# A change to a kernel

A Trainium2 kernel in Tile. Each change is traced through the code before it is run; then its result is given, and at the end why.

## The inputs

From the reference program:

~~~python
D_MODEL = 1024
BATCH = 1
SEQ = 512
DEPTH = 2
GRID_W = 64
CTX_LEN = 256
Q_BLOCK = 128
HEAD_DIM = 64
ROPE_BASE = 10000.0
EPS = 1e-6
D_MIX = D_MODEL
GROUP_WIDTH = D_MIX // 4
D_FF = 4 * D_MODEL
SSD_HEAD_DIM = 64
SSD_HEADS = GROUP_WIDTH // SSD_HEAD_DIM
SSD_INNER = SSD_HEADS * SSD_HEAD_DIM
SSD_GROUPS = 2
SSD_STATE = 64
SSD_CONV = 3
SSD_CHUNK = 128
SSD_CONV_CH = SSD_INNER + 2 * SSD_GROUPS * SSD_STATE
SSD_COLS = SSD_INNER + SSD_CONV_CH + 2 * SSD_HEADS
DIFF_V_DIM = HEAD_DIM
DIFF_HEADS = GROUP_WIDTH // DIFF_V_DIM
DIFF_QK_DIM = DIFF_V_DIM // 2
DIFF_WIDTH = DIFF_HEADS * DIFF_V_DIM
DIFF_COLS = 4 * DIFF_HEADS * DIFF_QK_DIM + DIFF_HEADS * DIFF_V_DIM
GQA_HEADS = GROUP_WIDTH // HEAD_DIM
GQA_KV_HEADS = GQA_HEADS // 2
GQA_COLS = (GQA_HEADS + 2 * GQA_KV_HEADS) * HEAD_DIM
MLA_V_DIM = HEAD_DIM
MLA_HEADS = GROUP_WIDTH // MLA_V_DIM
MLA_NOPE = HEAD_DIM
MLA_ROPE = HEAD_DIM // 2
MLA_Q_LORA = 3 * GROUP_WIDTH // 4
MLA_KV_LORA = GROUP_WIDTH // 2
~~~

The reference program's inputs, by name, type and shape:

~~~text
x: float32 [1, 512, 1024]
c: float32 [1, 1024]
ctx: float32 [1, 256, 1024]
c_ctx: float32 [1024]
mod_w: float32 [2, 1024, 6144]
mod_b: float32 [2, 6144]
norm1_g: float32 [2, 1024]
norm2_g: float32 [2, 1024]
w_in: float32 [2, 1024, 2408]
ssd_conv_w: float32 [2, 512, 3]
ssd_conv_b: float32 [2, 512]
ssd_dt_bias: float32 [2, 2, 4]
ssd_a_log: float32 [2, 2, 4]
ssd_d: float32 [2, 2, 4]
ssd_norm_g: float32 [2, 256]
diff_lambda: float32 [2, 4, 32]
diff_norm_g: float32 [2, 64]
gqa_q_norm: float32 [2, 64]
gqa_k_norm: float32 [2, 64]
mla_q_norm: float32 [2, 192]
mla_kv_norm: float32 [2, 128]
mla_w_uq: float32 [2, 192, 384]
mla_w_ukv: float32 [2, 128, 512]
w_out: float32 [2, 1024, 1024]
mlp_w1: float32 [2, 1024, 4096]
mlp_w2: float32 [2, 4096, 1024]
final_norm_g: float32 [1024]
~~~

## The kernel

This version passes the check below. Parts that the changes do not touch are left out, as marked.

~~~python
import math
from contextlib import ExitStack
import numpy as np
import concourse.bass as bass
import concourse.tile as tile
from concourse import mybir
from concourse.masks import make_identity
from concourse._compat import with_exitstack
F32 = mybir.dt.float32
F32R = mybir.dt.float32r
AF = mybir.ActivationFunctionType
ALU = mybir.AluOpType
AX = mybir.AxisListType
PSUM = bass.MemoryType.PSUM
DRAM = bass.MemoryType.DRAM
P = 128
D = 1024
KT = 8
NX = 512
NC = 256
NT = NX + NC
# ... lines 22 to 41 left out
T_OFF, _o = {}, 0
for _n, _c in TILES.items():
    T_OFF[_n] = _o
    _o += KT * len(_c)
T_SIZE = _o
# ... lines 47 to 51 left out
class Ctx:
    pass
class Weave:
    def __init__(self):
        self.live, self.n, self.now = [], 0, 0.0
    def add(self, gen, weight=1.0):
        self.live.append([self.now, self.n, gen, weight])
        self.n += 1
    def run(self):
        while self.live:
            self.live.sort(key=lambda e: e[:2])
            held = []
            for e in self.live:
                self.now = e[0]
                try:
                    c = next(e[2])
                except StopIteration:
                    self.live.remove(e)
                    break
                if c is not None:
                    for x in held:
                        x[0] = max(x[0], e[0])
                    e[0] += c * e[3]
                    break
# ... lines 76 to 81 stand in the diff
@with_exitstack
def hybrid_block_kernel(ctx: ExitStack, tc: tile.TileContext, a: dict, out: bass.AP, dbg=None):
    nc = tc.nc
    nc.scalar.preload_act_table_set("natural_log_exp_and_others")
# ... lines 86 to 94 stand in the diff
        return sb.tile(list(shape), dt, name=name, tag="unit", bufs=NL)
    def pair(name):
        return [unit(f"{name}h", dt=F32R), unit(f"{name}l", dt=F32R)]
    def sm(name, shape=(P, NT), dt=F32):
# ... lines 99 to 106 stand in the diff
        return sb.tile([P, n], F32, name=name, tag=f"mid{n}", bufs=bufs)
    def ps_s(name):
        return pp.tile([P, 1024], F32, name=name, tag="S", bufs=2)
    def ps_t(name):
        return pp.tile([P, 512], F32, name=name, tag="T", bufs=2)
    def ps_o(name):
        return pp.tile([P, 512], F32, name=name, tag="o", bufs=1)
    def ps_v(name):
        return pp.tile([P, 512], F32, name=name, tag="T", bufs=2)
    def ps_g(name):
        return pp.tile([P, 512], F32, name=name, tag="g", bufs=1)
    act = nc.scalar.activation
    tt = nc.vector.tensor_tensor
    ts = nc.vector.tensor_scalar
    stt = nc.vector.scalar_tensor_tensor
    gtt = nc.gpsimd.tensor_tensor
    mm = nc.tensor.matmul
    ld = nc.sync.dma_start
    def f(ap):
        return ap.bitcast(F32)
    XS = slice(0, NX)
    CS = slice(NX, NT)
    ALL = slice(0, P)
    par = const("par", [P, DEPTH * V_N + 2 * KT])
    ld(par, a["par"])
    h = []
    for k in range(KT):
        hk = unit(f"h0_{k}")
        ld(hk, a["xT"][:, k])
        h.append(hk)
    ident = const("ident", [P, P])
    make_identity(nc, ident)
    ones = const("ones", [P, P])
# ... lines 140 to 143 left out
    tt(out=sel, in0=ident[:, 0:2], in1=ident[:, 32:34], op=ALU.add)
    tt(out=sel, in0=sel, in1=ident[:, 64:66], op=ALU.add)
    tt(out=sel, in0=sel, in1=ident[:, 96:98], op=ALU.add)
# ... lines 147 to 149 left out
    act(cden, cden, AF.Exp, scale=-1.0)
    ts(cden, cden, 1.0, None, op0=ALU.add)
# ... lines 152 to 154 left out
    tt(out=sil[:, :, 0:2], in0=cc.rearrange("p (k s) -> p k s", s=2), in1=cden.rearrange("p (k s) -> p k s", s=2),
       op=ALU.mult)
# ... lines 157 to 177 left out
        tt(out=modT[:, 0, c : c + 4], in0=pq[:, 0:8].rearrange("p (k s) -> p k s", s=2),
           in1=col4(lay[0].v, V_MODB + c), op=ALU.add)
# ... lines 180 to 188 left out
    def mod_block(l, c):
        L = lay[l]
        n = 2 if l + 1 < DEPTH or c < MG1 else 1
        m = tiny(f"ma{l}_{c}", 4)
        for i in range(2):
            w = sb.tile([P, 512], F32, name=f"mv{l}_{c}_{i}", tag="wr", bufs=NWR)
            half = slice(512 * i, 512 * i + 512)
            ld(w, a["modw"][l, c, :, half])
# ... lines 197 to 199 left out
        stt(out=L.mod[:, c, 0:n], in0=m[:, 0:n], scalar=col(L.v, V_MODB + c), in1=m[:, 2 : 2 + n], op0=ALU.add, op1=ALU.add)
    def mod_gain(l, which, k0, k1):
        L = lay[l]
        off, voff = (MSC1, V_N1) if which == 1 else (MSC2, V_N2)
        key = f"gs{l}_{which}"
        if not hasattr(L, key):
            setattr(L, key, const(key, [P, KT, 2]))
        g = getattr(L, key)
        n = 2 if which == 1 or l + 1 < DEPTH else 1
        stt(out=g[:, k0:k1, 0:n], in0=L.mod[:, off + k0 : off + k1, 0:n], scalar=1.0,
            in1=L.v[:, voff + k0 : voff + k1].unsqueeze(2).to_broadcast([P, k1 - k0, n]), op0=ALU.add, op1=ALU.mult)
        return g
    def rstd(name, srcs, parts, r):
        for i, s in enumerate(parts):
            ps = ps_t(f"{name}_ms{i}")[:, 0 : s.stop - s.start]
            for j, (x, w) in enumerate(srcs):
                mm(ps, w, x[:, s], start=j == 0, stop=j == len(srcs) - 1)
            yield HOP
            yield from rstd_of(f"{name}_q{i}", ps, r, s)
    def rstd_of(name, ps, r, s):
        q = sm(name)
        act(r[:, s], ps, AF.Ln, bias=epsT)
        act(r[:, s], r[:, s], AF.Exp, scale=-0.5)
        act(q[:, s], r[:, s], AF.Square, scale=math.sqrt(0.5))
# ... lines 224 to 233 stand in the diff
        out = []
        for i, x in enumerate(src):
            n = x.shape[1]
# ... lines 237 to 243 stand in the diff
        n = len(w)
        for k in range(n):
            r = w[k][0].shape[0]
            for wi, xi in ((0, 0), (0, 1), (1, 0)):
                for o, t in outs:
                    mm(o, w[k][wi], xs[k][xi][0:r, t], start=k == 0 and wi == 0 and xi == 0, stop=k == n - 1 and wi == 1)
            yield sum(t.stop - t.start for _, t in outs) * 3 / 2400.0
    def big_gemm(name, w, xs, toks, evac, m=P):
        ps = ps_s(name)
        b = toks[0].start
        yield from gemm([(ps[0:m, t.start - b : t.stop - b], t) for t in toks], w, xs)
        evac(ps[0:m, 0 : toks[-1].stop - b], slice(b, toks[-1].stop))
    def side_gemm(name, w, xs, toks, evac, m=P):
        for i, t in enumerate(toks):
            ps = ps_g(f"{name}_{i}")
            yield from gemm([(ps[0:m, 0 : t.stop - t.start], t)], w, xs)
            evac(ps[0:m, 0 : t.stop - t.start], t)
    def ahead(jobs):
        jobs = list(jobs)
        nxt = jobs[0][0]()
        for i, (_, use) in enumerate(jobs):
            cur = nxt
            if i + 1 < len(jobs):
                nxt = jobs[i + 1][0]()
            yield from use(cur)
    def norm_stats(name, acc, s):
        r = sm(f"{name}_r")
        run(rstd(name, [(acc, ones)], [s], r))
        return r
    def norm_apply(name, rb, h, gain, shift, si, s, xn, ks=range(KT)):
        n = s.stop - s.start
        for k in ks:
            t = sm(f"{name}_t{k}")
            hi, lo = xn[k][0][:, s], xn[k][1][:, s]
# ... lines 278 to 290 left out
        act(t, t, AF.Exp, scale=-1.0)
        act(t, t, AF.Ln, bias=1.0)
        act(t, t, AF.Exp, scale=-1.0)
# ... lines 294 to 297 left out
        for ps, s in zip(psq, (XS, CS)):
# ... lines 299 to 317 left out
    ts(neg, tri, 1.0, 1e30, op0=ALU.subtract, op1=ALU.mult)
# ... lines 319 to 331 left out
    for l in range(DEPTH):
        L = lay[l]
        L.lam_init = 0.8 - 0.6 * math.exp(-0.3 * l)
        L.dg = const(f"dg{l}", [P, 1])
        ts(L.dg, col(L.v, V_DIFFG), 1.0 - L.lam_init, None, op0=ALU.mult)
        L.gq = const(f"gq{l}", [P, 2])
        ts(L.gq, L.v[:, V_GQA : V_GQA + 2], 0.125, None, op0=ALU.mult)
        L.an = const(f"an{l}", [P, 8])
        act(L.an, L.v[:, V_AL : V_AL + 8], AF.Exp)
        ts(L.an, L.an, -1.0, None, op0=ALU.mult)
        L.ds = const(f"ds{l}", [P, 2])
        tt(out=L.ds, in0=L.v[:, V_DS : V_DS + 2], in1=L.v[:, V_DS + 2 : V_DS + 4], op=ALU.add)
        lp = L.v[:, V_LAM : V_LAM + 128].rearrange("p (u v c) -> p u v c", u=2, v=2)
        lpr = mid(f"lpr{l}", 64, 1).rearrange("p (u c) -> p u c", u=2)
        tt(out=lpr, in0=lp[:, :, 0], in1=lp[:, :, 1], op=ALU.mult)
        ls = tiny(f"ls{l}", 2)
        nc.vector.tensor_reduce(out=ls, in_=lpr, axis=AX.X, op=ALU.add)
        act(ls, ls, AF.Exp)
        L.nlam = const(f"nlam{l}", [P, 1])
        tt(out=L.nlam, in0=ls[:, 1:2], in1=ls[:, 0:1], op=ALU.subtract)
        ts(L.nlam, L.nlam, -L.lam_init, None, op0=ALU.add)
    def rope32(x, rows, name):
        sh = sm(name)
        nc.vector.stream_shuffle(sh[rows, XS], x[rows, XS], HALF_SWAP)
        tt(out=x[rows, XS], in0=x[rows, XS], in1=C32[rows], op=ALU.mult)
        yield HOP
        gtt(out=sh[rows, XS], in0=sh[rows, XS], in1=S32[rows], op=ALU.mult)
        yield HOP
        tt(out=x[rows, XS], in0=x[rows, XS], in1=sh[rows, XS], op=ALU.add)
    hd = dp.tile([KT, P, NX], F32, name="hd", tag="hd", bufs=1)
    def mixers(l, xn, yd, h, ys):
        L = lay[l]
        full = l < DEPTH - 1
        TQ = 6 if full else 4
        NQ = NT if full else NX
        BOTH = [XS, CS]
        QT = BOTH if full else [XS]
        raw = {}
        done = set()
# ... lines 371 to 377 stand in the diff
                    raw[name] = unit(f"{name}{l}")
                act(raw[name][0 : ps.shape[0], s], ps, AF.Copy, scale=scale)
            return evac
        def proj(name, toks, evac, how, after=None):
            def use(w):
                yield from how(f"p{name}{l}", w, xn, toks, evac, len(TILES[name]))
                if after:
                    wv.add(after(), W_P)
            return (lambda: win(name), use)
        def v_jobs():
            L.dv = [unit(f"dv{l}_{i}", (P, 3, 256)) for i in range(2)]
            L.gv = unit(f"gv{l}", (P, 6, P))
            vps = []
            def use(w, q):
                if q == 0:
                    big = [ps_s(f"pv{l}_{i}") for i in range(2)]
                    vps.extend([big[0][:, 0:384], big[0][:, 512:896], big[1][:, 0:384], big[1][:, 512:896],
                                ps_t(f"pva{l}")[:, 0:384], ps_t(f"pvb{l}")[:, 0:384]])
                for kk in range(2):
                    k = 2 * q + kk
                    for t in range(6):
                        for wi, xi in ((0, 0), (1, 0), (0, 1)):
                            mm(vps[t], xn[k][xi][:, P * t : P * t + P], w[kk][wi],
                               start=k == 0 and wi == 0 and xi == 0, stop=k == KT - 1 and xi == 1)
                        yield 0.49
                if q == 3:
                    for t in range(6):
                        act(L.dv[t // 3][:, t % 3], vps[t][:, 0:256], AF.Copy)
                        nc.vector.tensor_copy(L.gv[:, t], vps[t][:, 256:384])
            return [(lambda q=q: weights(f"wv{l}_{q}", a["wv"][l, :, q], 384), lambda w, q=q: use(w, q)) for q in range(4)]
# ... lines 408 to 426 left out
        def scores(name, passes, t):
            u = Unit()
            u.name, u.t = name, t
            u.k0, u.n = (0, NT) if t < 4 else (NX, NC)
            u.ps = ps_s(f"{name}_s")
            cuts = [(0, 512), (512, 768)] if u.n == NT else [(0, 256)]
            for i, (q, k) in enumerate(passes):
                for b, e_ in cuts:
                    mm(u.ps[:, b:e_], q[:, P * t : P * t + P], k[:, u.k0 + b : u.k0 + e_], start=i == 0, stop=i == len(passes) - 1)
            return u
        def maxed(u):
            u.m = tiny(f"{u.name}_m", 3)
            nc.vector.tensor_reduce(out=u.m[:, 0:1], in_=u.ps[:, 0 : u.n], axis=AX.X, op=ALU.max, negate=True)
        def exped(u):
            u.p = pt(f"{u.name}_p")[:, 0 : u.n]
            act(u.p, u.ps[:, 0 : u.n], AF.Exp, bias=u.m[:, 0:1], accum_out=u.m[:, 1:2])
        def inverse(u):
            u.r = u.m[:, 2:3]
            nc.vector.reciprocal(u.r, u.m[:, 1:2])
# ... lines 446 to 462 left out
        def attend(begin, rest, middle, vcols, store, s_cost):
            us = []
            todo = [(t, hh) for t in range(TQ) for hh in range(2)]
            for i in range(len(todo) + 2):
                if 1 <= i <= len(todo):
                    middle(us[i - 1])
                if i < len(todo):
                    us.append(begin(*todo[i]))
                    yield s_cost * us[i].n
                    rest(us[i])
                if 1 <= i <= len(todo):
                    transposed(us[i - 1])
                    yield us[i - 1].n * 0.00085
                if i >= 2 and i % 2 == 1:
                    store(us[i - 2].t, pv(us[i - 3 : i - 1], vcols))
                    yield us[i - 2].n * 0.0032
        def finish(i, yo):
            ld(yd[i, :, 0:NQ], yo[:, 0:NQ])
            yield HOP_D
            done.add(f"y{i}")
        def diff_attn(j):
            while ("d", j) not in done:
                yield None
            yo = unit(f"yo{l}_{j}")
            def begin(t, hh):
                a, b = [scores(f"d{l}_{j}_{t}_{hh}_{m}", [(dst["dq", j, hh, m], dst["dk", j, hh, m])], t) for m in range(2)]
                a.b = b
                maxed(a)
                return a
            def rest(a):
                b, n = a.b, a.n
                exped(a)
                maxed(b)
                exped(b)
                inverse(a)
                gtt(out=a.p, in0=a.p, in1=a.r.to_broadcast([P, n]), op=ALU.mult)
            def middle(a):
                b = a.b
                inverse(b)
                ts(b.r, b.r, L.nlam, None, op0=ALU.mult)
                stt(out=a.p, in0=b.p, scalar=b.r, in1=a.p, op0=ALU.mult, op1=ALU.add)
            def vcols(hh, kt):
                return L.dv[kt // 3][:, kt % 3, 64 * (2 * j + hh) : 64 * (2 * j + hh) + 64]
# ... lines 506 to 511 stand in the diff
                yield HOP
                yield from rstd(f"dn{l}_{j}", [(q, B64)], QT, r)
# ... lines 514 to 537 stand in the diff
            for i, (m, x) in enumerate(xs_):
                q = sm(f"{name}_s{i}")
                act(q[0:m, 0:n], x[0:m, 0:n], AF.Square, scale=count ** -0.5)
                sqs.append((q[0:m], w[0:m]))
            yield HOP
# ... lines 543 to 549 stand in the diff
            for i in range(2):
                ld(L.r64[i], a["rope"][:, 2 + i])
            C64, S64 = L.r64
            yield from gnorm(f"gkn{l}", [(P, x)], B2, 64, [col(L.v, V_GK)], BOTH)
            sw = sm(f"gsw{l}")
            yield HOP
            act(sw[0:64, XS], x[64:128, XS], AF.Copy)
            nc.vector.tensor_copy(sw[64:128, XS], x[0:64, XS])
            tt(out=x[:, XS], in0=x[:, XS], in1=C64, op=ALU.mult)
            yield HOP
            gtt(out=sw[:, XS], in0=sw[:, XS], in1=S64, op=ALU.mult)
            yield HOP
            tt(out=x[0:64, XS], in0=x[0:64, XS], in1=sw[0:64, XS], op=ALU.subtract)
            tt(out=x[64:128, XS], in0=x[64:128, XS], in1=sw[64:128, XS], op=ALU.add)
            yield HOP
            hl = pair(f"hlgk{l}")
            split(hl[0], hl[1], x)
            yield HOP
            for g in range(2):
# ... lines 569 to 581 stand in the diff
            yield from gnorm(f"gqn{l}", [(P, qa), (P, qb)], B32, 64, [L.gq[:, 0:1], L.gq[:, 1:2]], QT)
            yield HOP
            t1, t2 = sm(f"gt1{l}"), sm(f"gt2{l}")
            gtt(out=t1[:, XS], in0=qa[:, XS], in1=S64, op=ALU.mult)
            gtt(out=t2[:, XS], in0=qb[:, XS], in1=S64, op=ALU.mult)
            tt(out=qa[:, XS], in0=qa[:, XS], in1=C64, op=ALU.mult)
            tt(out=qb[:, XS], in0=qb[:, XS], in1=C64, op=ALU.mult)
            yield HOP
            tt(out=qa[:, XS], in0=qa[:, XS], in1=t2[:, XS], op=ALU.subtract)
            tt(out=qb[:, XS], in0=qb[:, XS], in1=t1[:, XS], op=ALU.add)
            yield HOP
            hls = []
            for i, x in enumerate((qa, qb)):
                hl = pair(f"hlgq{l}_{i}")
                split(hl[0][:, 0:NQ], hl[1][:, 0:NQ], x[:, 0:NQ])
                hls.append(hl)
# ... lines 598 to 606 stand in the diff
            yield from gnorm(f"kvn{l}", [(P, ckv)], ones, P, [col(L.v, V_KVG)], BOTH)
            yield HOP
            kvn = pair(f"kvh{l}")
            split(kvn[0], kvn[1], ckv)
            xm = ((P, cq0), (64, cqx))
            yield from gnorm(f"cqn{l}", xm, ones, 192, [col(L.v, V_QG), col(L.v, V_QG + 1)], QT)
            cqn = []
            for i, (m, x) in enumerate(xm):
                hl = pair(f"cqh{l}_{i}")
                split(hl[0][0:m, 0:NQ], hl[1][0:m, 0:NQ], x[0:m, 0:NQ])
                cqn.append(hl)
            yield HOP
            yield from rope32(cqx, slice(64, 96), f"rk{l}")
# ... lines 620 to 625 stand in the diff
                ld(wu[0:m], a["wuq"][l, P * k : P * k + m])
                wus.append(sb.tile([P, 2, 384], F32R, name=f"wus{l}_{k}", tag="ws", bufs=NWS))
                split(wus[k][0:m, 0], wus[k][0:m, 1], wu[0:m])
            wk = sb.tile([P, 512], F32, name=f"wk{l}", tag="wr", bufs=NWR)
            ld(wk, a["wukv"][l])
            wks = sb.tile([P, 2, 512], F32R, name=f"wks{l}", tag="ws", bufs=NWS)
            split(wks[:, 0], wks[:, 1], wk)
            mv = [unit(f"mv{l}_{i}", (P, 3, 256)) for i in range(2)]
            L.mv = mv
            for t in range(6):
                po = ps_g(f"pmv{l}_{t}")
                for i, (wi, xi) in enumerate(((0, 0), (1, 0), (0, 1))):
                    mm(po[:, 0:256], kvn[xi][:, P * t : P * t + P], wks[:, wi, 256:512], start=i == 0, stop=i == 2)
                act(mv[t // 3][:, t % 3], po[:, 0:256], AF.Copy)
                yield 0.4
            def wsl(o, n):
                return [tuple(wus[k][0:m, i, o : o + n] for i in range(2)) for k, m in ((0, P), (1, 64))]
            msc = 96.0 ** -0.5
            qr = sm(f"qr{l}")
            def ev(ps, s):
                act(qr[:, s], ps, AF.Copy, scale=msc)
            yield from side_gemm(f"pqr{l}", wsl(256, P), cqn, QT, ev)
            yield HOP
            yield from rope32(qr, ALL, f"rq{l}")
            yield HOP
            qrh = pair(f"qrh{l}")
            split(qrh[0][:, 0:NQ], qrh[1][:, 0:NQ], qr[:, 0:NQ])
            yield HOP
            for j in range(2):
                qs = [pair(f"mq{l}_{2 * j + hh}") for hh in range(2)]
                ks = [pair(f"mk{l}_{2 * j + hh}") for hh in range(2)]
                def evq(ps, s):
                    for hh in range(2):
                        src = ps[64 * hh : 64 * hh + 64]
                        hi, lo = qs[hh][0][0:64, s], qs[hh][1][0:64, s]
                        act(hi, src, AF.Copy, scale=msc)
                        stt(out=lo, in0=src, scalar=msc, in1=f(hi), op0=ALU.mult, op1=ALU.subtract)
                def evk(ps, s):
                    for hh in range(2):
                        split(ks[hh][0][0:64, s], ks[hh][1][0:64, s], ps[64 * hh : 64 * hh + 64])
                yield from side_gemm(f"pqn{l}_{j}", wsl(P * j, P), cqn, QT, evq)
                yield from side_gemm(f"pkn{l}_{j}", [(wks[:, 0, P * j : P * j + P], wks[:, 1, P * j : P * j + P])], [kvn], BOTH, evk)
                for hh in range(2):
# ... lines 669 to 679 stand in the diff
            pd = ps_o(f"pdt{l}")
            for t in range(6):
                nc.tensor.transpose(pd[:, 8 * t : 8 * t + 8], raw["cqx"][96:104, P * t : P * t + P], ident[96:104, 96:104])
            dts = mid(f"dts{l}", 48, 7)
            e = mid(f"dte{l}", 48, 7)
            z = mid(f"dtz{l}", 48, 7)
            z2 = mid(f"dtq{l}", 48, 7)
            tt(out=dts.rearrange("p (d t h) -> p t d h", d=2, t=6),
               in0=pd[:, 0:48].rearrange("p (t d h) -> p t d h", t=6, d=2),
               in1=L.v[:, V_DTB : V_DTB + 8].rearrange("p (d h) -> p d h", d=2).unsqueeze(1).to_broadcast([P, 6, 2, 4]),
               op=ALU.add)
            yield HOP
            ts(z, dts, -1.0, None, op0=ALU.mult)
            tt(out=z, in0=z, in1=dts, op=ALU.min)
            act(e, z, AF.Exp)
            ts(z, e, 2.0, None, op0=ALU.add)
            nc.vector.reciprocal(z, z)
            tt(out=z, in0=z, in1=e, op=ALU.mult)
            tt(out=z2, in0=z, in1=z, op=ALU.mult)
            ts(e, z2, 1.0 / 15, 1.0 / 13, op0=ALU.mult, op1=ALU.add)
            for n in (11, 9, 7, 5, 3, 1):
                tt(out=e, in0=e, in1=z2, op=ALU.mult)
                ts(e, e, 1.0 / n, None, op0=ALU.add)
            tt(out=e, in0=e, in1=z, op=ALU.mult)
            ts(dts, dts, 0.0, None, op0=ALU.max)
            stt(out=dts, in0=e, scalar=2.0, in1=dts, op0=ALU.mult, op1=ALU.add)
            da = mid(f"da{l}", 48, 7)
            tt(out=v4(da), in0=v4(dts),
               in1=L.an.rearrange("p (d h) -> p d h", d=2).unsqueeze(2).to_broadcast([P, 2, 6, 4]), op=ALU.mult)
            yield HOP
# ... lines 710 to 721 left out
            act(dec, acs[:, 48:96], AF.Exp)
            nb = mid(f"nb{l}", 48, 7)
            ts(nb, dts, 1e-37, None, op0=ALU.max)
            act(nb, nb, AF.Ln)
            tt(out=nb, in0=nb, in1=acs[:, 0:48], op=ALU.subtract)
            S.da, S.wst, S.dec, S.nb = v4(da), v4(wst), v4(dec), v4(nb)
        def conv(name, i):
            def evac(ps, s):
                if name not in raw:
                    raw[name] = unit(f"cv{name}{l}")
                dst_ = raw[name][:, s]
                subs = [(0, NX), (NX, NT)] if s.stop - s.start == NT else [(0, s.stop - s.start)]
                for b, e_ in subs:
                    act(dst_[:, b:e_], ps[:, b:e_], AF.Identity, scale=col(L.v, V_CONVW + 3 * i + 1),
                        bias=col(L.v, V_CONVB + i))
                    stt(out=dst_[:, b + 1 : e_], in0=ps[:, b : e_ - 1], scalar=col(L.v, V_CONVW + 3 * i),
                        in1=dst_[:, b + 1 : e_], op0=ALU.mult, op1=ALU.add)
                    stt(out=dst_[:, b : e_ - 1], in0=ps[:, b + 1 : e_], scalar=col(L.v, V_CONVW + 3 * i + 2),
                        in1=dst_[:, b : e_ - 1], op0=ALU.mult, op1=ALU.add)
                t = sm(f"sg{name}{l}_{s.start}")[:, s]
                ts(t, dst_, -80.0, None, op0=ALU.max)
                sigmoid_of(t)
                gtt(out=dst_, in0=dst_, in1=t, op=ALU.mult)
            return evac
        def silu_z(name):
            def evac(ps, s):
                if name not in raw:
                    raw[name] = unit(f"sz{name}{l}")
                t = sm(f"zt{name}{l}_{s.start}")[:, s]
                ts(t, ps, -80.0, None, op0=ALU.max)
                sigmoid_of(t)
# ... lines 753 to 759 stand in the diff
            S.btm = unit(f"btm{l}", (P, 6, P))
            for t in range(6):
                tp = ps_o(f"tp{l}_{t}")
                for i in range(2):
                    nc.tensor.transpose(tp[:, P * i : P * i + P], xs_[i][:, P * t : P * t + P], ident)
                nc.tensor.transpose(tp[:, 256:384], bm[:, P * t : P * t + P], ident)
                act(S.xtm[t // 3][:, t % 3], tp[:, 0:256], AF.Copy)
                nc.vector.tensor_copy(S.btm[:, t], tp[:, 256:384])
            yield 2.0
            S.cd = [unit(f"cd{l}_{g}") for g in range(2)]
            for g in range(2):
                nc.vector.tensor_copy(S.cd[g][0:64, 0:NQ], cmx[64 * g : 64 * g + 64, 0:NQ])
                act(S.cd[g][64:128, 0:NQ], cmx[64 * g : 64 * g + 64, 0:NQ], AF.Copy)
            st = [unit(f"st{l}_{i}", (P, 3, 256)) for i in range(2)]
            for t in (4, 5, 0, 3, 1, 2):
                xw = sd(f"xw{l}_{t}", (P, 2, 4, 64))
                xv = S.xtm[t // 3][:, t % 3].rearrange("p (h c) -> p h c", h=4)
                for d in range(2):
                    gtt(out=xw[:, d], in0=xv, in1=S.wst[:, d, t].unsqueeze(2).to_broadcast([P, 4, 64]), op=ALU.mult)
                po = ps_o(f"pst{l}_{t}")
                for g in range(2):
                    for d in range(2):
                        mm(po[64 * d : 64 * d + 64, P * g : P * g + P], S.btm[:, t, 64 * g : 64 * g + 64],
                           xw[:, d, 2 * g : 2 * g + 2].rearrange("p h c -> p (h c)"), start=True, stop=True)
                act(st[t // 3][:, t % 3], po[:, 0:256], AF.Copy)
                yield 0.6
            S.hs = [unit(f"hs{l}_{i}", (P, 3, 256)) for i in range(2)]
            hs = lambda c: S.hs[c // 3][:, c % 3]
            for d, order in enumerate(((4, 5, 0, 1, 2, 3), (5, 4, 3, 2, 1, 0))):
# ... lines 789 to 807 left out
        def ssd_chunk(t):
# ... lines 809 to 839 left out
            yield HOP
            py = ps_o(f"py{l}_{t}")
            for j in range(2):
                o = py[:, P * j : P * j + P]
                for hh in range(2):
                    hd_ = 2 * j + hh
                    mm(o[64 * hh : 64 * hh + 64], xtm[:, 64 * hd_ : 64 * hd_ + 64], e_[0][:, hd_], start=True, stop=False)
                for hh in range(2):
                    hd_ = 2 * j + hh
                    mm(o[64 * hh : 64 * hh + 64], hs[:, 64 * hd_ : 64 * hd_ + 64], ea[:, hd_], start=False, stop=True)
                stt(out=xs_[j][:, tk], in0=xs_[j][:, tk], scalar=L.ds[:, j : j + 1], in1=o, op0=ALU.mult, op1=ALU.add)
            yield 1.3
        def ready(j):
            if ("dk", j, 1, 1) in dst and ("dq", j, 1, 1) in dst:
                done.add(("d", j))
        def dproj(n, how):
            toks = BOTH if n[:2] == "dk" else QT
            def after():
                yield from diff_prep(n[:2], int(n[2]))
                yield HOP_D
                ready(int(n[2]))
            return proj(n, toks, keep(n, 1.0 if n[:2] == "dk" else 32.0 ** -0.5), how, after)
        def setter(flag, fn=None, hop=HOP):
            def after():
                if fn:
                    yield from fn()
                yield hop
                done.add(flag)
            return after
        def gproj(n, how=side_gemm):
            toks = BOTH if n in ("cqx", "b", "xs0", "xs1", "gk", "ckv") else QT
# ... lines 871 to 877 stand in the diff
            if l == 0:
                for c in range(MG1, MG2):
                    yield c
        def support():
            if full:
                jobs = v_jobs() + [dproj("dk0", big_gemm), dproj("dq0", big_gemm), dproj("dk1", side_gemm), dproj("dq1", side_gemm)]
            else:
                jobs = [dproj("dq0", big_gemm), dproj("dq1", big_gemm)] + v_jobs() + [dproj("dk0", side_gemm), dproj("dk1", side_gemm)]
            jobs += [gproj(n) for n in ("gk", "ga", "gb", "cqx", "b", "xs0", "xs1", "c", "z0", "z1", "cq0", "ckv")]
            yield from ahead(jobs)
            while "mla" not in done:
                yield None
# ... lines 890 to 903 stand in the diff
                yield W_M
            done.add("mods")
        def split_y(i, y):
            ys[i] = pair(f"ys{l}_{i}")
            split(ys[i][0][:, 0:NQ], ys[i][1][:, 0:NQ], y[:, 0:NQ])
        def out1():
            while not done >= {f"y{i}" for i in range(6)} | {"support", "mods"}:
                yield None
            for k in range(KT):
                hk = unit(f"h{l + 1}_{k}")
                ld(hk[:, 0:NQ], a["xT"][:, k, 0:NQ] if l == 0 else hd[k])
                h.append(hk)
            for k in range(6):
                y32 = sm(f"y32{l}_{k}")
                ld(y32[:, 0:NQ], yd[k, :, 0:NQ])
                split_y(k, y32)
                yield HOP
            si, s = parts(full)[0]
# ... lines 922 to 928 stand in the diff
        def evac(ps, s):
            stt(out=h[k][:, s], in0=ps, scalar=L.mod[:, mg + k, si : si + 1], in1=h[k][:, s], op0=ALU.mult, op1=ALU.add)
        return evac
    def parts(full):
        return [(0, XS), (1, CS)] if full else [(0, slice(0, 256)), (0, slice(256, 512))]
    for l in range(DEPTH):
        L = lay[l]
        full = l < DEPTH - 1
        NQ = NT if full else NX
        toks = [XS, CS] if full else [XS]
        if l:
            for k in range(KT):
                ld(hd[k], h[k][:, XS])
        if dbg:
            dbg(f"xn{l}", [f(x) for x2 in xn for x in x2])
        yd = dp.tile([KT, P, NT], F32, name=f"yd{l}", tag=f"yd{l}", bufs=1)
        h, ys = [], {}
        mixers(l, xn, yd, h, ys)
        gain2 = mod_gain(l, 2, 0, KT)
        acc = sm(f"acc1_{l}")
        xn2 = [pair(f"xm{l}_{k}") for k in range(KT)]
        def out_done(k, si, s):
            squares(f"sq1_{l}_{k}_{s.start}", acc, k, h[k], s)
            if k == KT - 1:
                norm_part(f"n2_{l}_{s.start}", h, acc, gain2, L.mod[:, MSH2 : MSH2 + 8], si, s, xn2)
        def out2_jobs(si, s):
            def use(w, k4):
                for k in range(k4, k4 + 4):
                    c = k - k4
                    yield from big_gemm(f"pq{l}_{k}", [w[c], w[4 + c]], [ys[6], ys[7]], [s], residual(L, h, k, si, MG1))
                    out_done(k, si, s)
            return [(lambda k4=k4: weights(f"wq{l}_{k4}", [a["wout2"][l, i, :, P * k4 : P * k4 + 512] for i in range(2)], P),
# ... lines 961 to 977 left out
        at = {}
        def up_jobs(g, ss):
            def use(w, i):
                def evac(ps, s):
# ... lines 982 to 985 left out
                    hi, lo = at[g, i][0][:, s], at[g, i][1][:, s]
# ... lines 987 to 994 left out
        def down_jobs(g, si, ss, last=None):
# ... lines 996 to 1026 left out
        jobs = []
# ... lines 1028 to 1038 left out
def _axial(rot_dim):
    f4 = np.float32
    rows = NX // 64
# ... lines 1042 to 1057 left out
def _layout(i):
# ... lines 1059 to 1080 left out
    win, wv, modw, wout, w1, w2, wuq, wukv = [], [], [], [], [], [], [], []
# ... lines 1082 to 1110 left out
~~~

## The check

Each version is built for the chip and then run in the instruction-level simulator with its race detector on. The run must end, and the outputs must be finite and agree with the reference within bounds. A version can fail by a data race, a semaphore race, a deadlock, NaN or inf, wrong values, a read of memory that it has not written, or a refusal by the build. The simulator fills memory that was never written with NaN and refuses most reads of bytes that still belong to an earlier tile. Tile gives a tile its slot at its first write; tiles of one tag take their slots in the order in which the code first writes them, while other ready work may be reordered; a deadlock over slots is found when the kernel is built.

## Change 1, to the kernel above

~~~diff
--- before.py
+++ after.py
@@ -76,6 +76,9 @@
                 held.append(e)
             else:
                 raise RuntimeError("weave: no track can go on")
+def scaled(gen, w):
+    for c in gen:
+        yield c if c is None else c * w
 def run(gen):
     for c in gen:
         assert c is not None
@@ -86,9 +89,13 @@
     sb = ctx.enter_context(tc.tile_pool(name="sb", bufs=1))
     pp = ctx.enter_context(tc.tile_pool(name="pp", bufs=1, space=PSUM))
     dp = ctx.enter_context(tc.tile_pool(name="dp", bufs=1, space=DRAM))
-    NL, NSM, NP, NWR, NWS, NSD = 43, 4, 6, 6, 4, 3
+    NL, NSM, NP, NWR, NWS, NSD = 43, 4, 5, 6, 4, 3
     HOP, HOP_D = 1.4, 4.0
-    W_A, W_P, W_M, W_O = 1.6, 1.0, 8.0, 1.0
+    W_P, W_M, W_O, W_S = 1.0, 8.0, 3.0, 1.0
+    W_X = 2.0
+    G_AFTER, S_AFTER = "diff0", "diff1"
+    W_D0, W_G0, W_L0 = 1.6, 1.6, 1.6
+    W_D1, W_G1, W_L1 = 1.6, 1.6, 1.6
     def const(name, shape, dt=F32):
         return sb.tile(shape, dt, name=name, tag=name, bufs=1)
     def unit(name, shape=(P, NT), dt=F32):
@@ -99,8 +106,8 @@
         return sb.tile(list(shape), dt, name=name, tag="sm", bufs=NSM)
     def sd(name, shape):
         return sb.tile(list(shape), F32, name=name, tag="sd", bufs=NSD)
-    def pt(name, shape=(P, NT), dt=F32):
-        return sb.tile(list(shape), dt, name=name, tag="pt", bufs=NP)
+    def pt(name, shape=(P, NT)):
+        return sb.tile(list(shape), F32, name=name, tag="pt", bufs=NP)
     def tiny(name, n):
         return sb.tile([P, n], F32, name=name, tag="tiny", bufs=24)
     def mid(name, n, bufs):
@@ -224,10 +231,10 @@
         yield HOP
         stt(out=q[:, s], in0=ps, scalar=EPS, in1=q[:, s], op0=ALU.add, op1=ALU.mult)
         stt(out=r[:, s], in0=q[:, s], scalar=1.5, in1=r[:, s], op0=ALU.subtract, op1=ALU.mult, reverse0=True)
-    def split(hi, lo, src):
+    def split(hi, lo, src, sub=tt):
         act(hi, src, AF.Copy)
-        tt(out=lo, in0=src, in1=f(hi), op=ALU.subtract)
-    def weights(name, src, m):
+        sub(out=lo, in0=src, in1=f(hi), op=ALU.subtract)
+    def weights(name, src, m, sub=tt):
         if not isinstance(src, list):
             n = src.shape[1] // 2
             src = [src[:, 0:n], src[:, n : 2 * n]]
@@ -237,7 +244,7 @@
             w = sb.tile([P, n], F32, name=f"{name}_{i}", tag="wr", bufs=NWR)
             ld(w, x)
             s = sb.tile([P, 2, n], F32R, name=f"{name}s{i}", tag="ws", bufs=NWS)
-            split(s[:, 0], s[:, 1], w)
+            split(s[:, 0], s[:, 1], w, sub)
             out += [(s[:, 0, k * m : k * m + m], s[:, 1, k * m : k * m + m]) for k in range(n // m)]
         return out
     def gemm(outs, w, xs):
@@ -371,7 +378,7 @@
         wv = Weave()
         def win(name):
             m = len(TILES[name])
-            return weights(f"w{name}{l}", a["win"][l, :, T_OFF[name] : T_OFF[name] + KT * m], m)
+            return weights(f"w{name}{l}", a["win"][l, :, T_OFF[name] : T_OFF[name] + KT * m], m, gtt)
         def keep(name, scale=1.0):
             def evac(ps, s):
                 if name not in raw:
@@ -506,6 +513,7 @@
             def store(t, o):
                 nc.vector.tensor_copy(yo[:, P * t : P * t + P], o)
             yield from attend(begin, rest, middle, vcols, store, 0.00084)
+            done.add(f"diff{j}")
             def post():
                 q, r = sm(f"dsq{l}_{j}"), sm(f"dr{l}_{j}")
                 act(q[:, 0:NQ], yo[:, 0:NQ], AF.Square, scale=0.125)
@@ -514,24 +522,84 @@
                 stt(out=yo[:, 0:NQ], in0=yo[:, 0:NQ], scalar=L.dg, in1=r[:, 0:NQ], op0=ALU.mult, op1=ALU.mult)
                 yield from finish(2 + j, yo)
             wv.add(post(), W_P)
-        def plain_attn(name, j, jobs, vcols, kout, flag, s_cost):
-            while flag not in done:
+        def row_max(name, j, ops, rows):
+            mc = tiny(f"{name}mc{l}_{j}", 12)
+            for t in range(TQ):
+                for hh in range(2):
+                    u = scores(f"x{name}{l}_{j}_{t}_{hh}", [ops[hh]], t)
+                    nc.vector.tensor_reduce(out=mc[:, 2 * t + hh : 2 * t + hh + 1], in_=u.ps[:, 0 : u.n], axis=AX.X, op=ALU.max,
+                                            negate=True)
+                    yield 0.00042 * u.n
+            yield HOP
+            mr = sm(f"{name}mr{l}_{j}", dt=F32R)
+            for i, s in enumerate(QT):
+                pr = ps_g(f"{name}pm{l}_{j}_{i}")
+                for t in range(s.start // P, s.stop // P):
+                    mm(pr[0:2, P * t - s.start : P * t - s.start + P], mc[:, 2 * t : 2 * t + 2], ident, start=True, stop=True)
+                act(mr[0:2, s], pr[0:2, 0 : s.stop - s.start], AF.Copy)
+            yield HOP
+            for hh in range(2):
+                ld(f(rows[hh][:, 0:NQ]), f(mr[hh : hh + 1, 0:NQ]))
+            yield HOP_D
+            done.add((f"{name}max", j))
+        def keyed_attn(name, j, passes, vcols, kout):
+            while (f"{name}max", j) not in done:
                 yield None
             yo = unit(f"y{name}{l}_{j}")
-            def begin(t, hh):
-                u = scores(f"{name}{l}_{j}_{t}_{hh}", jobs()[2 * j + hh], t)
-                maxed(u)
-                return u
-            def middle(u):
-                inverse(u)
-                ts(u.p, u.p, u.r, None, op0=ALU.mult)
-            def store(t, o):
-                act(yo[:, P * t : P * t + P], o, AF.Copy)
-            yield from attend(begin, exped, middle, lambda hh, kt: vcols(2 * j + hh, kt), store, s_cost)
-            if kout == 4:
-                wv.add(finish(kout + j, yo), W_P)
-            else:
-                split_y(kout + j, yo)
+            steps = []
+            for s in QT:
+                kts = range(6) if s == XS else range(4, 6)
+                b = Ctx()
+                b.s, b.n = s, s.stop - s.start
+                steps += [(b, kt, i == 0, i == len(kts) - 1) for i, kt in enumerate(kts)]
+            left = [len(QT)]
+            ps_ = {}
+            def post(b):
+                yield HOP
+                pz = ps_g(f"z{name}{l}_{j}_{b.s.start}")
+                for hh in range(2):
+                    mm(pz[64 * hh : 64 * hh + 64, 0 : b.n], ones[:, 0:64], b.acc[:, hh], start=True, stop=True)
+                yield HOP
+                rc = sm(f"rc{name}{l}_{j}_{b.s.start}")
+                nc.vector.reciprocal(rc[:, 0 : b.n], pz[:, 0 : b.n])
+                tt(out=yo[:, b.s], in0=b.o[:, 0 : b.n], in1=rc[:, 0 : b.n], op=ALU.mult)
+                left[0] -= 1
+                if left[0] == 0:
+                    if kout == 4:
+                        yield from finish(kout + j, yo)
+                    else:
+                        split_y(kout + j, yo)
+                        done.add(f"y{kout + j}")
+            for i in range(len(steps) + 2):
+                if i < len(steps):
+                    b, kt, first, last = steps[i]
+                    ps = ps_s(f"{name}{l}_{j}_{i}_s")
+                    for hh in range(2):
+                        jobs = passes(hh)
+                        for c, (k, q) in enumerate(jobs):
+                            mm(ps[:, 512 * hh : 512 * hh + b.n], k[:, P * kt : P * kt + P], q[:, b.s], start=c == 0,
+                               stop=c == len(jobs) - 1)
+                    yield 2 * len(jobs) * b.n / 2400
+                    p = pt(f"{name}{l}_{j}_{i}_p", (P, 2, b.n))
+                    act(p, ps.rearrange("p (h n) -> p h n", h=2)[:, :, 0 : b.n], AF.Exp)
+                    if not first:
+                        if ps_[i - 1] is b.p0:
+                            b.acc = pt(f"{name}{l}_{j}_{i}_a", (P, 2, b.n))
+                            gtt(out=b.acc, in0=b.p0, in1=p, op=ALU.add)
+                        else:
+                            gtt(out=b.acc, in0=b.acc, in1=p, op=ALU.add)
+                    else:
+                        b.p0 = p
+                    ps_[i] = p
+                if i >= 2:
+                    b, kt, first, last = steps[i - 2]
+                    if first:
+                        b.o = ps_v(f"{name}{l}_{j}_{i}_o")
+                    for hh in range(2):
+                        mm(b.o[64 * hh : 64 * hh + 64, 0 : b.n], vcols(2 * j + hh, kt), ps_[i - 2][:, hh], start=first, stop=last)
+                    yield b.n * 0.00175
+                    if last:
+                        wv.add(post(b), W_P)
         def gnorm(name, xs_, w, count, gains, parts):
             n = parts[-1].stop
             sqs, r = [], sm(f"{name}_r")
@@ -543,7 +611,7 @@
             yield from rstd(name, sqs, parts, r)
             for (m, x), g in zip(xs_, gains):
                 stt(out=x[0:m, 0:n], in0=x[0:m, 0:n], scalar=g[0:m], in1=r[0:m, 0:n], op0=ALU.mult, op1=ALU.mult)
-        gks, gqs = [], []
+        gks, gqs, gqm = [], [], []
         def gqa_k():
             x = raw["gk"]
             L.r64 = [unit(f"r64{l}_{i}", (P, NX)) for i in range(2)]
@@ -569,13 +637,14 @@
                 ss = []
                 for i in range(2):
                     s = unit(f"gks{l}_{g}_{i}", dt=F32R)
-                    for b in range(4):
+                    for b in range(4 - 2 * i):
                         r0 = 64 * (b % 2) + 32 * g
                         ld(f(s[32 * b : 32 * b + 32]), f(hl[i][r0 : r0 + 32]))
                     ss.append(s)
+                nc.gpsimd.memset(f(ss[1][64:65]), 1.0)
                 gks.append(ss)
         def gqa_q():
-            while "gk" not in done:
+            while not {"gk", G_AFTER} <= done:
                 yield None
             qa, qb = raw["ga"], raw["gb"]
             C64, S64 = L.r64
@@ -598,9 +667,19 @@
             yield HOP
             for hd_ in range(4):
                 s = unit(f"gqs{l}_{hd_}", dt=F32R)
+                m = unit(f"gqm{l}_{hd_}", dt=F32R)
                 for b in range(4):
                     ld(f(s[32 * b : 32 * b + 32, 0:NQ]), f(hls[b % 2][b // 2][32 * hd_ : 32 * hd_ + 32, 0:NQ]))
+                for b in range(2):
+                    ld(f(m[32 * b : 32 * b + 32, 0:NQ]), f(hls[b][0][32 * hd_ : 32 * hd_ + 32, 0:NQ]))
                 gqs.append(s)
+                gqm.append(m)
+        def gqa_q2():
+            yield from gqa_q()
+            yield HOP_D
+            for j in range(2):
+                wv.add(row_max("g", j, [(gqs[i], gks[i // 2][0]) for i in (2 * j, 2 * j + 1)],
+                               [gqm[i][64:65] for i in (2 * j, 2 * j + 1)]), W_X)
         mjobs, mst = [], {}
         def mla_prep():
             cqx, cq0, ckv = raw["cqx"], raw["cq0"], raw["ckv"]
@@ -620,6 +699,7 @@
             yield HOP
             krh = pair(f"krh{l}")
             split(krh[0][64:96], krh[1][64:96], cqx[64:96, :])
+            nc.gpsimd.memset(f(krh[0][96:97]), 1.0)
             wus = []
             for k, m in ((0, P), (1, 64)):
                 wu = sb.tile([P, 384], F32, name=f"wu{l}_{k}", tag="wr", bufs=NWR)
@@ -669,11 +749,11 @@
                     hd_ = 2 * j + hh
                     for i in range(2):
                         ld(f(qs[hh][i][64:96, 0:NQ]), f(qrh[i][32 * hd_ : 32 * hd_ + 32, 0:NQ]))
-                        ld(f(ks[hh][i][64:96]), f(krh[i][64:96]))
-                    q, k = qs[hh], ks[hh]
-                    mjobs.append([(q[0][0:96], k[0][0:96]), (q[0][0:96], k[1][0:96]), (q[1][0:96], k[0][0:96])])
+                        ld(f(ks[hh][i][64 : 97 - i]), f(krh[i][64 : 97 - i]))
+                    mjobs.append((qs[hh], ks[hh]))
                 yield HOP_D
-                done.add(("m", j))
+                wv.add(row_max("m", j, [(mjobs[i][0][0][0:96], mjobs[i][1][0][0:96]) for i in (2 * j, 2 * j + 1)],
+                               [mjobs[i][0][0][96:97] for i in (2 * j, 2 * j + 1)]), W_X)
         v4 = lambda ap: ap.rearrange("p (d t h) -> p d t h", d=2, t=6)
         S = Ctx()
         def ssd_dt():
@@ -753,7 +833,7 @@
                 tt(out=raw[name][:, s], in0=ps, in1=t, op=ALU.mult)
             return evac
         def ssd_track():
-            while not {"ssd", "dt"} <= done:
+            while not {"ssd", "dt", S_AFTER} <= done:
                 yield None
             xs_, bm, cmx = [raw["xs0"], raw["xs1"]], raw["b"], raw["c"]
             S.xtm = [unit(f"xtm{l}_{i}", (P, 3, 256)) for i in range(2)]
@@ -871,7 +951,7 @@
             ev = {"b": lambda: conv("b", 2), "c": lambda: conv("c", 3), "xs0": lambda: conv("xs0", 0),
                   "xs1": lambda: conv("xs1", 1), "z0": lambda: silu_z("z0"), "z1": lambda: silu_z("z1")}.get(
                       n, lambda: keep(n))()
-            after = {"cqx": setter("dt", ssd_dt), "gk": setter("gk", gqa_k), "gb": setter("g", gqa_q, HOP_D),
+            after = {"cqx": setter("dt", ssd_dt), "gk": setter("gk", gqa_k), "gb": setter("g", gqa_q2, HOP_D),
                      "c": setter("ssd"), "z1": setter("z"), "ckv": setter("mla")}.get(n)
             return proj(n, toks, ev, how, after)
         def modjobs():
@@ -890,14 +970,19 @@
             yield from mla_prep()
             done.add("support")
         def attn():
+            wd, wg, wl = (W_D0, W_G0, W_L0) if l == 0 else (W_D1, W_G1, W_L1)
             for j in range(2):
-                yield from diff_attn(j)
+                yield from scaled(diff_attn(j), wd)
             for j in range(2):
-                yield from plain_attn("g", j, lambda: [[(gqs[i], gks[i // 2][0]), (gqs[i], gks[i // 2][1])] for i in range(4)],
-                                      lambda hh, kt: L.gv[:, kt, 64 * (hh // 2) : 64 * (hh // 2) + 64], 4, "g", 0.00084)
+                yield from scaled(keyed_attn(
+                    "g", j, lambda hh: [(gks[j][0], gqs[2 * j + hh]), (gks[j][1][0:65], gqm[2 * j + hh][0:65])],
+                    lambda hd_, kt: L.gv[:, kt, 64 * (hd_ // 2) : 64 * (hd_ // 2) + 64], 4), wg)
             for j in range(2):
-                yield from plain_attn("m", j, lambda: mjobs,
-                                      lambda hh, kt: L.mv[kt // 3][:, kt % 3, 64 * hh : 64 * hh + 64], 6, ("m", j), 0.00126)
+                def mla_passes(hh):
+                    q, k = mjobs[2 * j + hh]
+                    return [(k[0][0:97], q[0][0:97]), (k[1][0:96], q[0][0:96]), (k[0][0:96], q[1][0:96])]
+                yield from scaled(keyed_attn(
+                    "m", j, mla_passes, lambda hd_, kt: L.mv[kt // 3][:, kt % 3, 64 * hd_ : 64 * hd_ + 64], 6), wl)
         def mods():
             for c in modjobs():
                 mod_block(l, c)
@@ -922,7 +1007,7 @@
             yield from ahead([(lambda k=k: weights(f"wo{l}_{k}", a["wout"][l, k, :, 0 : 6 * P], P),
                                lambda w, k=k: side_gemm(f"po{l}_{k}", w, ys, [s], residual(L, h, k, si, MG1)))
                               for k in range(KT)])
-        for gen, w in ((attn(), W_A), (support(), 1.0), (ssd_track(), 1.0), (mods(), 1.0), (out1(), W_O)):
+        for gen, w in ((attn(), 1.0), (support(), 1.0), (ssd_track(), W_S), (mods(), 1.0), (out1(), W_O)):
             wv.add(gen, w)
         wv.run()
     def residual(L, h, k, si, mg):
~~~

### Trace

1. The hunks in order.
- Weave: `scaled` multiplies yielded costs.
- Constants: NP goes from 6 to 5, with new weights, `G_AFTER = "diff0"` and `S_AFTER = "diff1"`.
- `pt`: loses its dtype.
- `split`, `weights`, `win`: the subtraction moves to `gtt` for the projection weights (tags `wr`, `ws`).
- `diff_attn`: adds flag `diff{j}`.
- `plain_attn` becomes `row_max` (tags tiny, S, sm, g) and `keyed_attn` (unit, S, pt, T, g, sm).
- `gqa_k`: block loop 4 - 2i, plus a ones row 64.
- `gqa_q`: new gate, four more `gqm` unit tiles, then two `row_max` tracks.
- MLA: ones row 96, `row_max` tracks.
- `ssd_track`: new gate.
- `attn`: new passes and scaling.
- Track weights change.

2. Does the gpsimd subtraction touch PSUM? In `weights` the source is `w`, the `wr` SBUF tile, and both outputs are `ws`. All are SBUF, so the rule that GpSimd has no PSUM port is met. In `keyed_attn`, `gtt` takes `b.p0`, `p` and `b.acc`, all from `pt`. That closes.

3. Do the GQA rows match? `gqs` block b is `hls[b % 2][b // 2]`: qa hi, qb hi, qa lo, qb lo. `gks[0]` blocks read rows 64(b%2)+32g: first half, second half, repeated. The first pass gives kh·(qh+ql). `gks[1]` holds two lo blocks in rows 0:64 and 1.0 in row 64; `gqm` holds qa hi and qb hi in 0:64, and row 64 comes from `ld(f(rows[hh][:, 0:NQ]), ...)`. The second pass gives kl·qh minus the maximum. Every one of the 65 rows is written. In `gks[1]`, rows above 65 are never written and never read.

4. MLA: `krh[0][96:97]` is 1.0 and `ld(f(ks[hh][i][64 : 97 - i]), ...)` carries it for i=0 only. `q[0][0:97]` has row 96 from `row_max`. The hi·hi pass uses 97 rows, the others 96. Closed.

5. Maximum row: `mc` holds 12 columns, 2t+hh for t up to 5. The matmul with `ident` turns `mc[:, 2t:2t+2]` into rows 0:2 at columns P*t - s.start; XS covers t 0..3, CS t 4..5. The maximum leaves out the lo K part (for MLA the lo q part too), a small difference, and the same row enters the numerator and the sum, so the ratio holds.

6. Softmax sum: with i counting steps, XS has kt 0..5 and CS kt 4,5. At the second step `ps_[i - 1] is b.p0` makes the accumulator; later steps add. `pz` sums 128 partitions for each head into 64 rows. `b.o` halves lie on partitions 0:64 and 64:128, different quadrants, so their start flags do not clear each other. Closed.

7. Slots of `pt` at the block change (i=7): the previous `acc`, the new `acc`, and p for steps 5, 6, 7. That is five, equal to NP. Step 8 reuses the slot of p5. It holds with none to spare.

8. Space: `pt` goes from 6·3072 = 18432 to 5·4096 = 20480 bytes, and tiny grows from 4 to 12 floats. Unit 43·3072 = 132096, sm 12288, wr 12288 and ws 16384 are known, but the constants stand in lines left out, so the total cannot be formed.

9. Unit slots when `gqa_q` runs in layer 0. Times from the yields: the v jobs take 48·0.49 = 23.5 and a full projection 768·8·3/2400 = 7.7. So dk0 and dq0 end near 39, gk near 62, gb near 77, cqx near 85, b near 93. One diff head pair costs 1.6·(7168·0.00169 + 3584·0.0032), about 38. With prep and HOP_D, diff0 runs from about 48 to 86 and diff1 to about 124. The gate lets `gqa_q` start near 86; its gnorm and hops put the stacking near 97.

10. Live unit tiles there:
- xn, 8 pairs: 16, needed until ckv.
- `dst` of j=1, keyed by kind, hh and m: 8. The body of `diff_prep` is left out; eight is inferred from the keys.
- `dv` 2, `gv` 1, the diff1 `yo` 1.
- `gks` 4.
- `raw["cqx"]` and `raw["b"]`: 2.
- `hls` 4, read by the loads of the last head.

That is 38. The loop then takes gqs, gqm alternately. gqs3 is the seventh, making 45 against NL = 43. Without `gqm` the total was 42.

11. Does exceeding 43 alone stop the build? Not necessarily. Other ready work may pass a stalled unit write; diff1 itself needs only S, T, pt and tiny slots, and when it ends its 8 `dst` tiles come free. For the gks loads near 75 a similar excess is met in that benign way. So the question is whether diff1 can still finish.

12. `row_max` answers that. After one HOP_D, near 101, `wv.add(row_max("g", j, ...), W_X)` starts both tracks while diff1 goes on to about 124. Each calls `scores(...)`, which takes `ps_s`, tag S with two slots, and writes `mc` in tag tiny. The j=1 track reads `gqs[3]` at t=0, hh=1. Its S tile is written in code order ahead of diff1's remaining S tiles. That write waits for gqs3; gqs3 waits for a unit slot; the slots that could come free are `dst`, `dv` and `yo` of diff1, whose last reads follow S tiles standing behind the j=1 score. `hls` cannot free, since the head 3 loads read it. xn needs ckv, whose path must first write xs0 and later unit tiles behind gqs3. That is a closed cycle.

13. Was the old code exposed? `gqa_q` then ended at `gqs.append(s)` and took no S or tiny slot, so diff1 could always drain. The coupling is new.

14. A second tight place: `ps_v` shares tag T (2) with `ps_t` of `rstd`. The previous `b.o` stays until `rc` (sm) is written in `post`, while the next `b.o` is live. An MLA gnorm holding sm tiles in that window asks for a third T tile and its `r` may precede `rc` in sm order. This is possible rather than certain.

15. Later MLA stage: mjobs 16, GQA 12, ssd raws and states up to about 15 are also near 43, and `row_max("m")` again takes S tiles inside the gqa attention. Same shape of hazard.

16. Weighing: arithmetic, operand placement and written rows close. The leading fault is the slot cycle among tags unit and S in step 12, found at build. It rests on an inferred `dst` count and on weave times, with a margin of two slots; if it does not occur, the version probably passes. The forecast is a deadlock, with real uncertainty.

Verdict before the run: it deadlocks (chance of passing: 45 in 100).

### Result

The version deadlocked.

~~~text
DeadlockException: Deadlock detected!
Tile d0_1_0_0_0_t0_1957 (needed by I-1958, InstMatmult from kernel.py::459) is waiting for a slot of tag 'T' of pool 'pp' (bufs=2); all of that tag's slots are held by dn0_0_ms0_1939, gqn0_ms0_1936.
Tile gqn0_q0_1980 (needed by I-1983, InstActivation from kernel.py::230) is waiting for a slot of tag 'sm' of pool 'sb' (bufs=4); all of that tag's slots are held by dsq0_0_1883, gqn0_r_1878, gqn0_s0_1879, gqn0_s1_1881.
Tile d0_1_1_1_0_s_2068 (needed by I-2069, InstMatmult from kernel.py::442) is waiting for a slot of tag 'S' of pool 'pp' (bufs=2); all of that tag's slots are held by d0_1_1_0_0_s_1994, d0_1_1_0_1_s_1997.
Tile wc0s0_2348 (needed by I-2349, InstActivation from kernel.py::235) is waiting for a slot of tag 'ws' of pool 'sb' (bufs=4); all of that tag's slots are held by wxs00s0_1842, wxs00s1_1847, wxs10s0_2129, wxs10s1_2134.
Tile wz00_0_2574 (needed by I-2575, InstDMACopy from kernel.py::245) is waiting for a slot of tag 'wr' of pool 'sb' (bufs=6); all of that tag's slots are held by mv0_28_0_2187, mv0_28_1_2191, mv0_29_0_2416, mv0_29_1_2420, wc0_0_2346, wc0_1_2351.
Tile pxs00_1_2231 (needed by I-2232, InstMatmult from kernel.py::256) is waiting for a slot of tag 'g' of pool 'pp' (bufs=1); all of that tag's slots are held by pxs00_0_2137.
If the tiles on a line above must be live at the same time, raise bufs= for their tag or give some of them another tag.
  line 1192, in kernel: with tile.TileContext(nc) as tc:
~~~

## Trying a fix

The `sm` line closes the cycle. `dsq0_0_1883`, `gqn0_r_1878`, `gqn0_s0_1879` and `gqn0_s1_1881` hold all four slots, so `gqn0_q0_1980` cannot be written. The squares free only after the second part's matmul, which needs a `T` slot. `dn0_0_ms0_1939` and `gqn0_ms0_1936` hold both and each waits for a `q`. `G_AFTER = "diff0"` set this off: `gqa_q` starts beside the `post` of diff0, and two norms need more than four `sm` tiles. A repair must let one norm through at a time, in `gnorm` and in `post`. Step 12's cycle stands behind it: stacking before `diff1` likely needs 46 units against 43. Stacking must wait for `diff1`, and the SSD units for the `mla` flag, when `xn` is no longer needed.

~~~diff
--- before.py
+++ after.py
@@ -94,5 +94,5 @@
     W_P, W_M, W_O, W_S = 1.0, 8.0, 3.0, 1.0
     W_X = 2.0
-    G_AFTER, S_AFTER = "diff0", "diff1"
+    G_AFTER, S_AFTER = "diff0", "mla"
     W_D0, W_G0, W_L0 = 1.6, 1.6, 1.6
     W_D1, W_G1, W_L1 = 1.6, 1.6, 1.6
@@ -516,4 +516,7 @@
             done.add(f"diff{j}")
             def post():
+                while "norm" in done:
+                    yield None
+                done.add("norm")
                 q, r = sm(f"dsq{l}_{j}"), sm(f"dr{l}_{j}")
                 act(q[:, 0:NQ], yo[:, 0:NQ], AF.Square, scale=0.125)
@@ -521,4 +524,5 @@
                 yield from rstd(f"dn{l}_{j}", [(q, B64)], QT, r)
                 stt(out=yo[:, 0:NQ], in0=yo[:, 0:NQ], scalar=L.dg, in1=r[:, 0:NQ], op0=ALU.mult, op1=ALU.mult)
+                done.discard("norm")
                 yield from finish(2 + j, yo)
             wv.add(post(), W_P)
@@ -603,4 +607,7 @@
         def gnorm(name, xs_, w, count, gains, parts):
             n = parts[-1].stop
+            while "norm" in done:
+                yield None
+            done.add("norm")
             sqs, r = [], sm(f"{name}_r")
             for i, (m, x) in enumerate(xs_):
@@ -612,4 +619,5 @@
             for (m, x), g in zip(xs_, gains):
                 stt(out=x[0:m, 0:n], in0=x[0:m, 0:n], scalar=g[0:m], in1=r[0:m, 0:n], op0=ALU.mult, op1=ALU.mult)
+            done.discard("norm")
         gks, gqs, gqm = [], [], []
         def gqa_k():
@@ -667,4 +675,6 @@
             yield HOP
             for hd_ in range(4):
+                while "diff1" not in done:
+                    yield None
                 s = unit(f"gqs{l}_{hd_}", dt=F32R)
                 m = unit(f"gqm{l}_{hd_}", dt=F32R)
~~~

One norm holds at most two squares, `r` and one `q`, so four `sm` slots let it finish, and its holder yields only costs. Stacking after `diff1` puts every diff1 score ahead of `row_max` in tag S and leaves about 41 units. The new risk is the MLA stage: the later SSD start and eight stacked tiles per pair come close to 43 while the second GQA pair runs, and counts resting on left-out lines may be off. No arithmetic changes. Chance of passing: 50 in 100.

The patched version passed the check.

The pass confirms the three gates together, not each alone; the patched version was not run on a chip. By the code, the `norm` flag alone removes the reported cycle. The waits for `diff1` and `mla` answer no wait that the message names, and may add more order than needed: the counts of 46 and about 41 units rest on a guess at the left-out `diff_prep`, and overlap is given up. "A repair must" is too strong: separate starts would also do. `dn0_0_ms0` first lacks `dr0_0`, not "a `q`". Other `sm` tiles, such as `t1`, `t2`, `sw`, `qr`, `mr` and `rc`, stay outside the flag, so four slots are enough for one norm only if those tiles can free without waiting for it.

## Why change 1 failed

A tile takes its slot at its first write, as the check's text says, and here the slot frees only after its last reader. Two norms woven together must therefore be counted as one set of `sm` and `T` tiles, through every part of `rstd`. The earlier kernel had no such guard: `gqa_q` waited only on `while "gk" not in done`, and likely weave timing kept it apart from diff0's `post`.

On a chip. The build stops while the instructions are being ordered, so no program exists and nothing reaches a chip.

The trace in hindsight. The outcome was reached by a wrong cause. Step 12's "That is a closed cycle" is not shown: the message names no `unit` wait and no `row_max` tile, and the stall comes before any `gqs` is loaded. Step 16's "slot cycle among tags unit and S" should be `sm` and `T`, and its "if it does not occur, the version probably passes" fails, since the build deadlocked without that cycle being reported.

Step 7's "Step 8 reuses the slot of p5" is false: layer 0 has 6 + 2 = 8 steps, 0 to 7, so i=8 makes no `p`. Step 14 named the right tags but the wrong pair, MLA's gnorm with `b.o`; the patched version keeps that tag sharing and passed. Step 13's "so diff1 could always drain. The coupling is new" does not follow: it counts only `S` and `tiny`, while the gnorm of `gqa_q` already took `T` and `sm` slots in the old code, and diff1 needs `T`.

Steps 9 and 10 rested on weave times and an inferred `dst` count. Step 9 put the start of `gqa_q` at the end of diff0, where `post` is spawned too, but no step counted the two together. Step 12's cycle stays unsettled: the failing build stopped earlier, and the patched version stacks only after `diff1`.

To carry over. When a change of gates or weights can make two tracks run side by side, count the tiles that both hold in every tag they share, up to the point where each tile is last read. For two norms that means the `sm` and `T` tiles through every part of `rstd`. Check whether the gate's flag is set before or after the other track finishes.
